# A change to a kernel

A Trainium2 kernel in raw Bass. Each change is traced through the code before it is run; then its result is given, and at the end why.

## The inputs

From the reference program:

~~~python
D_MODEL = 1024
BATCH = 1
SEQ = 1024
DEPTH = 2
N_MIXERS = 3
EPS = 1e-6
NEG_BIG = -1e30
POOL_WINDOWS = (2, 4, 8, 16)
POOL_WIDTH = 2 * D_MODEL
POOL_GROUP = POOL_WIDTH // len(POOL_WINDOWS)
ATT_GROUPS = ((128, 1), (512, 4), (2048, 16))
ATT_HEAD_DIM = 128
ATT_HEADS = D_MODEL // ATT_HEAD_DIM
ATT_WIDTH = ATT_HEADS * ATT_HEAD_DIM
ROPE_DIM = ATT_HEAD_DIM // 4
ROPE_THETA = 500000.0
RET_HEADS = 4
RET_QK_DIM = D_MODEL // RET_HEADS
RET_V_DIM = 2 * D_MODEL // RET_HEADS
RET_QK = RET_HEADS * RET_QK_DIM
RET_V = RET_HEADS * RET_V_DIM
RET_CHUNK = 128
RET_THETA = 10000.0
RET_DECAY_BASE = 5.0
N_POOL_LAYERS = len(range(0, DEPTH, N_MIXERS))
N_ATT_LAYERS = len(range(1, DEPTH, N_MIXERS))
N_RET_LAYERS = len(range(2, DEPTH, N_MIXERS))
kernel_name = "hybrid_pool_dilattn_retention_encoder"
F32 = jnp.float32
_drawn_inputs = setup_inputs
def setup_inputs(seed: int = 0) -> dict:
    key = jax.random.key(seed)
    ks = jax.random.split(key, 20)
    n_g = len(ATT_GROUPS)
    def dense(k, shape, fan_in):
        return jax.random.normal(k, shape, F32) * (fan_in ** -0.5)
    def gain(k, shape):
        return 1.0 + 0.02 * jax.random.normal(k, shape, F32)
    x = jax.random.normal(ks[0], (BATCH, SEQ, D_MODEL), F32)
    pool_norm = gain(ks[1], (N_POOL_LAYERS, D_MODEL))
    pool_w_in = dense(ks[2], (N_POOL_LAYERS, D_MODEL, 2 * POOL_WIDTH), D_MODEL)
    pool_w_group = dense(ks[3], (N_POOL_LAYERS, len(POOL_WINDOWS), POOL_GROUP, POOL_GROUP), POOL_GROUP)
    pool_scale = gain(ks[4], (N_POOL_LAYERS, POOL_WIDTH))
    pool_w_out = dense(ks[5], (N_POOL_LAYERS, POOL_WIDTH, D_MODEL), POOL_WIDTH)
    att_norm = gain(ks[6], (N_ATT_LAYERS, D_MODEL))
    att_w_in = dense(ks[7], (N_ATT_LAYERS, D_MODEL, 3 * n_g * ATT_WIDTH + ATT_WIDTH), D_MODEL)
    att_q_norm = gain(ks[8], (N_ATT_LAYERS, n_g, ATT_HEAD_DIM))
    att_k_norm = gain(ks[9], (N_ATT_LAYERS, n_g, ATT_HEAD_DIM))
    att_w_out = dense(ks[10], (N_ATT_LAYERS, ATT_WIDTH, D_MODEL), ATT_WIDTH)
    ret_norm = gain(ks[11], (N_RET_LAYERS, D_MODEL))
    ret_w_in = dense(ks[12], (N_RET_LAYERS, D_MODEL, 4 * RET_QK + 2 * RET_V), D_MODEL)
    ret_decay = (RET_DECAY_BASE + jnp.arange(RET_HEADS, dtype=F32))[None, None, :] \
        + 0.1 * jax.random.normal(ks[13], (N_RET_LAYERS, 2, RET_HEADS), F32)
    ret_w_out = dense(ks[14], (N_RET_LAYERS, RET_V, D_MODEL), RET_V)
    return {"x": x,
            "pool_norm": pool_norm, "pool_w_in": pool_w_in, "pool_w_group": pool_w_group,
            "pool_scale": pool_scale, "pool_w_out": pool_w_out,
            "att_norm": att_norm, "att_w_in": att_w_in, "att_q_norm": att_q_norm,
            "att_k_norm": att_k_norm, "att_w_out": att_w_out,
            "ret_norm": ret_norm, "ret_w_in": ret_w_in, "ret_decay": ret_decay, "ret_w_out": ret_w_out}
def setup_inputs(seed=0):
    import zlib
    import numpy as np
    out = dict(_drawn_inputs(seed))
    spreads = {}
    factors = {'pool_norm': 3.948,
     'pool_scale': 6.204,
     'att_norm': 8.0,
     'att_q_norm': 8.0,
     'att_k_norm': 8.0}
    for name, (base, spread) in spreads.items():
        noise = np.random.default_rng([zlib.crc32(name.encode()), seed]).standard_normal(out[name].shape)
        drawn = base * np.exp(spread * noise) if base else spread * noise
        out[name] = __import__('jax').numpy.asarray(drawn.astype(out[name].dtype))
    for name, factor in factors.items():
        out[name] = (out[name] * factor).astype(out[name].dtype)
    return out
~~~

## The kernel

This version passes the check below. Parts that the changes do not touch are left out, as marked.

~~~python
from contextlib import ExitStack
import concourse.bass as bass
from concourse import mybir
F32 = mybir.dt.float32
F32R = mybir.dt.float32r
I32 = mybir.dt.int32
ALU = mybir.AluOpType
ACT = mybir.ActivationFunctionType
AX_X = mybir.AxisListType.X
P = 128
EPS = 1e-6
ROPE = 32
SIDE = 64
STRIDE = (1, 4, 8)
RES = STRIDE[-1]
WINDOWS = (2, 4, 8, 16)
PAD = 8
def encoder_program(nc, x, pool_norm, pool_w_in, pool_w_group, pool_scale, pool_w_out, att_norm, att_w_in,
                    att_q_norm, att_k_norm, att_w_out, ident_d, mask0_d, mask1_d, mask2_d, cos_d, sin_d,
                    edge_d, out):
    T, D = x.shape[1], x.shape[2]
    TB, KD = T // P, D // P
    PW = pool_w_out.shape[1]
    NG = len(WINDOWS)
    GB = PW // NG // P
    HD = P
    H = D // HD
    NA = 3
    HALF = 4
    SCALE = float(HD) ** -0.5
    TPAD = T + SIDE
    KW = T + 2 * SIDE
    NCHUNK = (H // HALF) * NA
    Q, K, V, G, Z = range(5)
    CHUNKS = ((0, 0), (1, 0), (0, 1), (0, 2), (1, 1), (1, 2))
    PARTS = []
# ... lines 37 to 44 left out
    x1_d = nc.dram_tensor("x1_spill", (T, D), F32, kind="Internal").ap()
    x2_d = nc.dram_tensor("x2_spill", (TB, P, D), F32, kind="Internal").ap()
    u0_d = nc.dram_tensor("u0_spill", (H // HALF, T, HALF * HD), F32, kind="Internal").ap()
    u1_d = nc.dram_tensor("u1_spill", (H // HALF, TB, P, HALF * HD), F32, kind="Internal").ap()
    st_d = nc.dram_tensor("stat_spill", (H // HALF, T, 2 * HALF), F32, kind="Internal").ap()
# ... lines 50 to 78 left out
    for c, part in PARTS:
# ... lines 80 to 86 left out
    NU = len(units)
    R0, R1, RAW = 4, 6, 2
    def slot(u):
        return u % R0 if u < UNITS0 else (u - UNITS0) % R1
    ctx = ExitStack()
    with ctx:
        def sb(name, shape, dt, stack=ctx):
            return stack.enter_context(nc.sbuf_tensor(name, shape, dt))
        sems = {}
        def sem(name):
            if name not in sems:
                sems[name] = ctx.enter_context(nc.semaphore(name))
            return sems[name]
# ... lines 100 to 125 left out
        with ExitStack() as l1:
# ... lines 127 to 135 left out
            with ExitStack() as lq:
                qn = sb("qn", [P, 2, HALF * HD], F32, lq)
                qT = sb("qT", [P, 2, HALF, P], F32, lq)
            yTh = sb("yTh", [P, 2, HALF, P], F32R, l1)
            yTl = sb("yTl", [P, 2, HALF, P], F32R, l1)
            with ExitStack() as lc:
                hold = sb("hold", [P, 2, HALF * HD], F32, lc)
                cosw = sb("cosw", [P, TB, ROPE], F32, lc)
                sinw = sb("sinw", [P, TB, ROPE], F32, lc)
            gate = sb("gate", [P, 3, HALF * HD], F32, l1)
            ropeA = sb("ropeA", [P, HALF, ROPE], F32, l1)
            ropeB = sb("ropeB", [P, HALF, ROPE], F32, l1)
            qss = sb("qss", [P, HALF], F32, l1)
            qvar = sb("qvar", [P, HALF], F32, l1)
            qrstd = sb("qrstd", [P, HALF], F32, l1)
            stat = sb("stat", [P, NA, TB, 2, HALF], F32, l1)
            st0 = sb("st0", [P, TB, 2, HALF], F32, l1)
            fac = sb("fac", [P, NA, TB, HALF], F32, l1)
            fden = sb("fden", [P, NA, TB, HALF], F32, l1)
            fmin = sb("fmin", [P, TB, HALF], F32, l1)
            pp = sb("pp", [P, 2, 256], F32, l1)
            pt = sb("pt", [P, 2, 256], F32, l1)
            vv = sb("vv", [P, TB, HALF * HD], F32, l1)
            with ExitStack() as lk:
                kT = sb("kT", [P, HALF, KW], F32, lk)
            with ExitStack() as lx:
                xb = sb("xb", [P, 4, D], F32, lx)
        pair = [ctx.enter_context(nc.psum_tensor(f"pair{i}", [P, 1024], F32)) for i in range(4)]
        def bank(i):
            return pair[i // 2][:, 512 * (i % 2):512 * (i % 2) + 512]
        def wview(u, lo):
            src, k, n = units[u]
            t = w0 if u < UNITS0 else w1
            return t[:, slot(u), 1 if lo else 0, :].rearrange("p (k c) -> p k c", k=k)
        xin = [sem(f"xin{i}") for i in range(TB)]
        raw_in = [sem(f"raw_in{i}") for i in range(RAW)]
        w_hi, w_lo, w_lo_pool, w_used = sem("w_hi"), sem("w_lo"), sem("w_lo_pool"), sem("w_used")
# ... lines 173 to 185 left out
        qn_done, rope_done, qt_done, qkT_done, v_done = (sem("qn_done"), sem("rope_done"), sem("qt_done"),
                                                         sem("qkT_done"), sem("v_done"))
        s_done, masked, p_done, ptr_done, pt_ready, pv_done, u_evac = (
            sem("s_done"), sem("masked"), sem("p_done"), sem("ptr_done"), sem("pt_ready"), sem("pv_done"),
            sem("u_evac"))
# ... lines 191 to 194 left out
        th_done, gate_ready, y_ready = sem("th_done"), sem("gate_ready"), sem("y_ready")
# ... lines 196 to 214 left out
        before = {}
# ... lines 216 to 242 left out
        def mask_of(g, b):
            if g == 0:
                return mask0[:, 0 if b == 0 else (2 if b == TB - 1 else 1), :]
            return mask1[:, b // 4, :] if g == 1 else mask2[:, :]
        def value_blocks(g, b):
            if g == 0:
                return [(b - 1) % TB, b]
            return [b % 4, b % 4 + 4] if g == 1 else [b]
        def key_count(g):
            return P if g == 2 else 2 * P
        def keys(g, b, h):
            if g == 0:
                return kT[:, h, P * b:P * b + 2 * P].rearrange("p (v c) -> p v c", c=P)
            v = value_blocks(g, b)
            blocks = kT[:, h, SIDE:SIDE + T].rearrange("p (v c) -> p v c", c=P)
            return blocks[:, v[0]:v[-1] + 1:max(v[-1] - v[0], 1), :]
        def natural(t, kd):
            return t[:, kd + 1, :]
        def tokens(t, kd, g, b, part, moved):
# ... lines 262 to 266 left out
            return t[:, kd, P * b:P * b + P]
        def tile_at(t):
            return *PARTS[t // TB], t % TB
        def step_of(c, part, b):
            return TB * PARTS.index((c, part)) + b
        FIRST = (0, 1, 3, 4, 5, 6, 7)
        LEAD = 5
        def tile_bank(t):
            return bank(FIRST[t % len(FIRST)] if t < 2 * TB else t % 2)
        def bank_before(t):
            return t - len(FIRST) if t < 2 * TB else t - 2
        def transposed_in(t):
            n = t - LEAD if 0 <= t - LEAD < TB else t - 2
            return n if 0 <= n < NT and tile_at(n)[1] == K and (n >= TB or t == n + LEAD) else None
        def qk_number(c, part, b):
            return 2 * TB * c + (TB if part == Q else 0) + b
        NT = len(PARTS) * TB
        NQK = NCHUNK * 2 * TB
        def attended(t):
            t -= 2
            if 0 <= t < NT and tile_at(t)[1] == Q:
                return TB * tile_at(t)[0] + t % TB
            return None
        def half_step(t, part, lag):
            for half in range(H // HALF):
                b = t - step_of(last_chunk(half), part, lag)
                if 0 <= b < TB:
                    return TB * half + b
            return None
        def half_of(c):
            return CHUNKS[c][0]
        def group(c):
            return CHUNKS[c][1]
        def row_number(t):
            return TB * half_of(tile_at(t)[0]) + t % TB
        def rows_before(c):
            return TB * (half_of(c - 1) + 1) if c and group(c - 1) == NA - 1 else 0
        def last_chunk(half):
            return CHUNKS.index((half, NA - 1))
        def chunk_of(m):
            return last_chunk(m // TB)
        def spill_number(c, b):
            return TB * [n for n in range(NCHUNK) if CHUNKS[n][1] < NA - 1].index(c) + b
        def moved_rows(t):
            return t - FOLD if t > FOLD else 0
        SPILLED = {half: TB * (half + 3) for half in range(H // HALF)}
        FOLD = step_of(1, Q, TB - 1)
        def pairs(t):
            a, z = attended(t), attended(t - 1)
            for i in range(4):
                j = 2 * (i // 2)
                if i % 2 == 0 or (a is None and z is None):
                    yield (), (), ()
                elif a is not None:
                    s, first = 4 * a + j, 4 * TB * (a // TB)
                    yield (s, s + 1), (s - 2, s - 1) if s > first else (), (s - 4, s - 3) if s > first + 2 else ()
                else:
                    s = 4 * z + 4 + j
                    yield (), (s - 2, s - 1) if j == 0 else (), (s - 4, s - 3)
        def block_at(n):
            return n // (HALF * TB), n % HALF, n // HALF % TB
        POOL_UNITS = [*range(UNITS0, UNITS0 + 4)]
        def x_pair(layer, tb):
            return pair[2 if (layer, tb) == (0, 1) else 3]
        def lo_ready(u):
# ... lines 332 to 338 left out
        def after(key):
            return unit_of[key] + R0
        def next_part(t):
            return (t // TB + 1) * 4 + UNITS0
        def early_split(t):
            steps = (3, 4) if t < TB else (3, 5)
            return next_part(t) + steps.index(t % TB) if t < NT - TB and t % TB in steps else None
        def late_split(t):
            return t == LEAD if t < TB else t < NT - TB and t % TB == TB - 1
        rowsh, rowsl = hTh[:, 1:KD + 1, :], hTl[:, 1:KD + 1, :]
# ... lines 349 to 423 left out
            def split_lo(u):
                pool.wait_ge(w_hi, u + 1)
                nc.gpsimd.tensor_tensor(lo_view(u), raw[:, u % RAW, :], hi_view(u).bitcast(F32),
                                        ALU.subtract).then_inc(w_lo_pool, 1)
# ... lines 428 to 462 left out
        def _(pe):
# ... lines 464 to 467 left out
            def transpose_x(layer, tb):
                n = layer * TB + tb
                pe.wait_ge(xn_done, n + 1)
                if tb and n > 1:
                    pe.wait_ge(hlo_done, n)
                elif layer:
                    pe.wait_ge(*released(before["x"]))
                buf = (bufU, bufS)[tb % 2]
                for kd in range(KD):
                    last = nc.tensor.transpose(x_pair(layer, tb)[:, kd * P:kd * P + P], buf[:, kd * P:kd * P + P],
                                               ident[:, :])
                last.then_inc(xt_done, 1)
# ... lines 480 to 513 left out
            X_AFTER = (3, 4, 5, 7)
# ... lines 515 to 580 left out
            def project_out(t, i):
# ... lines 582 to 586 left out
                if i == 0 or t == NT - 1:
                    if b == 0:
                        pe.wait_ge(masked, HALF * TB * (c + 1))
                        pe.wait_ge(u_evac, TB * (c + 1))
                    elif b == 1:
                        pe.wait_ge(pt_ready, HALF * TB * (c + 1))
                    else:
                        pe.wait_ge(out_ready, m - 1)
# ... lines 595 to 614 left out
            def transpose_y(m):
                c, b = chunk_of(m), m % TB
                pe.wait_ge(y_ready, m + 1)
                if b == 0:
                    pe.wait_ge(qkT_done, 2 * TB * (c + 1))
                else:
                    pe.wait_ge(ylo_done, m)
                for h in range(HALF):
                    last = nc.tensor.transpose(bank(2)[:, P * h:P * h + P], vv[:, b, HD * h:HD * h + HD], ident[:, :])
                last.then_inc(yt_done, 1)
            def transpose_qk(t):
                c, part, b = tile_at(t)
                n = qk_number(c, part, b)
                pe.wait_ge(rope_done, n + 1)
                if n:
                    pe.wait_ge(qkT_done, n)
                if part == K and b == 0 and rows_before(c):
                    pe.wait_ge(ylo_done, rows_before(c))
                for h in range(HALF):
                    last = nc.tensor.transpose(bank(2)[:, P * h:P * h + P], qn[:, n % 2, P * h:P * h + P], ident[:, :])
                last.then_inc(qt_done, 1)
            def scores(n):
                c, h, b = block_at(n)
                pe.wait_ge(qkT_done, qk_number(c, Q, b) + 1)
                if n >= 2:
                    pe.wait_ge(masked, n - 1)
                if b == 0 and h == 0 and rows_before(c):
                    pe.wait_ge(out_ready, rows_before(c))
                nc.tensor.matmul(bank(5 + n % 2)[:, 0:key_count(group(c))].rearrange("p (v c) -> p v c", c=P),
                                 qT[:, b % 2, h, :], keys(group(c), b, h), start=True, stop=True).then_inc(s_done, 1)
            def transpose_p(n):
                c, h, b = block_at(n)
                pe.wait_ge(p_done, n + 1)
                if n >= 2:
                    pe.wait_ge(pt_ready, n - 1)
                for i in range(key_count(group(c)) // P):
                    last = nc.tensor.transpose(bank(3 + n % 2)[:, P * i:P * i + P], pp[:, n % 2, P * i:P * i + P],
                                               ident[:, :])
                last.then_inc(ptr_done, 1)
            def values(n):
                c, h, b = block_at(n)
                if b == 0 and h == 0:
                    pe.wait_ge(v_done, TB * (c + 1))
                pe.wait_ge(pt_ready, n + 1)
                if h == 0 and n:
                    pe.wait_ge(u_evac, n // HALF)
                vb = value_blocks(group(c), b)
                for i, v in enumerate(vb):
                    last = nc.tensor.matmul(bank(7)[:, P * h:P * h + P], pt[:, n % 2, P * i:P * i + P],
                                            vv[:, v, HD * h:HD * h + HD], start=(i == 0), stop=(i == len(vb) - 1))
                last.then_inc(pv_done, 1)
            pe.wait_ge(o_added, 2 * TB * NG)
            for t in range(TB // 2):
                pe.wait_ge(hlo_done, TB + t + 1)
                for i in range(4):
                    project(t, i)
                transpose_x(1, TB // 2 + t)
            for t in range(TB // 2, NT):
                for i, (to_score, to_transpose, to_value) in enumerate(pairs(t)):
                    if t <= TB // 2 + 1 and i == 0:
                        pe.wait_ge(hlo_done, TB + t + 1 if t == TB // 2 else 2 * TB)
                    if tile_at(t)[1] == Z:
                        project_out(t, i)
                    else:
                        project(t, i)
                    if i == 1 and transposed_in(t) is not None:
                        transpose_qk(transposed_in(t))
                    if i == 1 and half_step(t, Z, -2) is not None:
                        transpose_y(half_step(t, Z, -2))
                    for n in to_score:
                        scores(n)
                    for n in to_transpose:
                        transpose_p(n)
                    for n in to_value:
                        values(n)
                if tile_at(t - 1)[1] == Q:
                    transpose_qk(t - 1)
        @block.vector
        def _(dve):
            steps = [0]
            def link(ins):
                steps[0] += 1
                ins.then_inc(dve_step, 1)
                dve.wait_ge(dve_step, steps[0])
            def split_lo(u):
                dve.wait_ge(w_hi, u + 1)
                nc.vector.tensor_tensor(lo_view(u), raw[:, u % RAW, :], hi_view(u).bitcast(F32),
                                        ALU.subtract).then_inc(w_lo, 1)
# ... lines 703 to 708 left out
            def norm_x(layer):
                def lows(tb):
                    n = layer * TB + tb
                    dve.wait_ge(hhi_done, n + 1)
                    nc.vector.tensor_tensor(rowsl[:, :, P * tb:P * tb + P],
                                            x_pair(layer, tb)[:, :].rearrange("p (k c) -> p k c", k=KD),
                                            rowsh[:, :, P * tb:P * tb + P].bitcast(F32), ALU.subtract).then_inc(hlo_done, 1)
                def scale(tb):
                    dve.wait_ge(rstd_done, layer * TB + tb + 1)
                    if tb >= 2:
                        dve.wait_ge(xt_done, layer * TB + tb - 1)
                    nc.vector.scalar_tensor_tensor(out=(bufU, bufS)[tb % 2][:, 0:D], in0=xs[:, tb, :],
                                                   scalar=rstd[:, tb:tb + 1], in1=bufG[:, :], op0=ALU.mult,
                                                   op1=ALU.mult).then_inc(xn_done, 1)
                def add(tb):
                    add_out(NG - 1, 1, (tb,))
# ... lines 725 to 838 left out
            def fold(g, part):
                i, g = NA * (part == K) + g, min(g, 1)
                hr = ROPE // 2
                w = wrow[:, i, :].unsqueeze(1)
                nc.vector.tensor_tensor(cosw[:, :, :], cosb[:, g, :, :], w.to_broadcast([P, TB, ROPE]), ALU.mult)
                nc.vector.tensor_tensor(sinw[:, :, 0:hr], sinb[:, g, :, 0:hr],
                                        w[:, :, hr:].to_broadcast([P, TB, hr]), ALU.mult)
                link(nc.vector.tensor_tensor(sinw[:, :, hr:], sinb[:, g, :, hr:],
                                             w[:, :, 0:hr].to_broadcast([P, TB, hr]), ALU.mult))
            def mean_square(t):
                n = qk_number(*tile_at(t))
                x4 = qn[:, n % 2, :].rearrange("p (h e) -> p h e", h=HALF)
                dve.wait_ge(qsq_done, n + 1)
                nc.vector.tensor_reduce(qss[:, :], x4, AX_X, ALU.add).then_inc(qss_done, 1)
            def norm_and_rotate(t):
                n = qk_number(*tile_at(t))
                x4 = qn[:, n % 2, :].rearrange("p (h e) -> p h e", h=HALF)
                dve.wait_ge(qrstd_done, n + 1)
                nc.vector.tensor_tensor(x4, tile_bank(t).rearrange("p (h e) -> p h e", h=HALF),
                                        qrstd[:, :].unsqueeze(2).to_broadcast([P, HALF, HD]),
                                        ALU.mult).then_inc(qn_done, 1)
                dve.wait_ge(qn_done, n + 1)
                b = t % TB
                hr = ROPE // 2
                cw, sw = cosw[:, b, :].unsqueeze(1), sinw[:, b, :].unsqueeze(1)
                nc.vector.tensor_tensor(ropeA[:, :, :], x4[:, :, 0:ROPE], cw.to_broadcast([P, HALF, ROPE]), ALU.mult)
                nc.vector.tensor_tensor(ropeB[:, :, 0:hr], x4[:, :, hr:ROPE],
                                        sw[:, :, 0:hr].to_broadcast([P, HALF, hr]), ALU.mult)
                link(nc.vector.tensor_tensor(ropeB[:, :, hr:], x4[:, :, 0:hr],
                                             sw[:, :, hr:].to_broadcast([P, HALF, hr]), ALU.mult))
                nc.vector.tensor_tensor(x4[:, :, 0:ROPE], ropeA[:, :, :], ropeB[:, :, :], ALU.add).then_inc(rope_done, 1)
            def row_max(n):
                c, h, b = block_at(n)
                g, kn = group(c), key_count(group(c))
                dve.wait_ge(s_done, n + 1)
                if n >= 2:
                    dve.wait_ge(ptr_done, n - 1)
                if b == 0 and h == 0 and g == 0 and c:
                    dve.wait_ge(st_out, 16 * half_of(c))
                elif b == 0 and h == 0 and g == 1:
                    dve.wait_ge(mask_done, 2)
                nc.vector.tensor_tensor_reduce(pp[:, n % 2, 0:kn], bank(5 + n % 2)[:, 0:kn], mask_of(g, b), -SCALE,
                                               3e38, ALU.add, ALU.min, stat[:, g, b, 0, h:h + 1]).then_inc(masked, 1)
            def take_pt(n):
                c, h, b = block_at(n)
                kn = key_count(group(c))
                dve.wait_ge(ptr_done, n + 1)
                if n >= 2:
                    dve.wait_ge(pv_done, n - 1)
                nc.vector.tensor_copy(pt[:, n % 2, 0:kn], bank(3 + n % 2)[:, 0:kn]).then_inc(pt_ready, 1)
            def factors(half):
                dve.wait_ge(st0_in, 16 * (half + 1))
                dve.wait_ge(p_done, HALF * TB * (last_chunk(half) + 1))
                link(nc.vector.tensor_tensor(fmin[:, :, :], st0[:, :, 0, :], stat[:, 1, :, 0, :], ALU.min))
                link(nc.vector.tensor_tensor(fmin[:, :, :], fmin[:, :, :], stat[:, 2, :, 0, :], ALU.min))
                nc.vector.tensor_tensor(fac[:, 0, :, :], fmin[:, :, :], st0[:, :, 0, :], ALU.subtract)
                nc.vector.tensor_tensor(fac[:, 1, :, :], fmin[:, :, :], stat[:, 1, :, 0, :], ALU.subtract)
                nc.vector.tensor_tensor(fac[:, 2, :, :], fmin[:, :, :], stat[:, 2, :, 0, :],
                                        ALU.subtract).then_inc(f_sub, 1)
                dve.wait_ge(f_exp, half + 1)
                nc.vector.tensor_tensor(fden[:, 0, :, :], fac[:, 0, :, :], st0[:, :, 1, :], ALU.mult)
                nc.vector.tensor_tensor(fden[:, 1, :, :], fac[:, 1, :, :], stat[:, 1, :, 1, :], ALU.mult)
                link(nc.vector.tensor_tensor(fden[:, 2, :, :], fac[:, 2, :, :], stat[:, 2, :, 1, :], ALU.mult))
                link(nc.vector.tensor_tensor(fmin[:, :, :], fden[:, 0, :, :], fden[:, 1, :, :], ALU.add))
                link(nc.vector.tensor_tensor(fmin[:, :, :], fmin[:, :, :], fden[:, 2, :, :], ALU.add))
                link(nc.vector.reciprocal(fmin[:, :, :], fmin[:, :, :]))
                nc.vector.scalar_tensor_tensor(out=fac[:, :, :, :].rearrange("p g b h -> p g (b h)"),
                                               in0=fac[:, :, :, :].rearrange("p g b h -> p g (b h)"), scalar=0.5,
                                               in1=fmin[:, :, :].rearrange("p b h -> p (b h)").unsqueeze(1).to_broadcast(
                                                   [P, NA, TB * HALF]), op0=ALU.mult, op1=ALU.mult).then_inc(f_ready, 1)
                dve.wait_ge(f_ready, half + 1)
            def merge(m):
# ... lines 911 to 916 left out
                nc.vector.tensor_tensor(u01, u01, fac[:, 0:2, b, :].unsqueeze(3).to_broadcast([P, 2, HALF, HD]), ALU.mult)
                link(nc.vector.tensor_tensor(u2, u2, fac[:, 2, b, :].unsqueeze(2).to_broadcast(heads), ALU.mult))
                link(nc.vector.tensor_tensor(vv[:, b, :], vv[:, b, :], ub[:, k, :], ALU.add))
                nc.vector.tensor_tensor(vv[:, b, :], vv[:, b, :], ub[:, k + 1, :], ALU.add).then_inc(merged, 1)
                dve.wait_ge(merged, m + 1)
                dve.wait_ge(gate_ready, m + 1)
                nc.vector.tensor_tensor(vv[:, b, :], vv[:, b, :], gate[:, m % 3, :], ALU.mult).then_inc(y_ready, 1)
            def take_gate(t):
                m = row_number(t)
                dve.wait_ge(th_done, m + 1)
                nc.vector.scalar_tensor_tensor(out=gate[:, m % 3, :], in0=gate[:, m % 3, :], scalar=1.0,
                                               in1=tile_bank(t), op0=ALU.add, op1=ALU.mult).then_inc(gate_ready, 1)
            def y_low(m):
                dve.wait_ge(yhi_done, m + 1)
                nc.vector.tensor_tensor(yTl[:, m % 2, :, :], bank(2).rearrange("p (h t) -> p h t", h=HALF),
                                        yTh[:, m % 2, :, :].bitcast(F32), ALU.subtract).then_inc(ylo_done, 1)
            def move_low(kd):
                if kd:
                    dve.wait_ge(lo_moved, kd)
                    dve.wait_ge(proj_done, FOLD + kd)
                nc.vector.tensor_copy(hTl[:, kd, 0:T].rearrange("p (r i) -> p r i", r=RES),
                                      hTl[:, kd + 1, 0:T].rearrange("p (i r) -> p r i", r=RES).bitcast(F32)).then_inc(
                    lo_moved, 1)
            def add_rows(t):
                b = t % TB
                m = row_number(t)
                dve.wait_ge(x1_in[m % 4], 16 * (m // 4 + 1))
                dve.wait_ge(proj_done, t + 1)
                if t == NT - 1:
                    for hf in range(2):
                        features = slice(512 * hf, 512 * hf + 512)
                        dve.wait_ge(proj_done, t + 1 + hf)
                        nc.vector.tensor_tensor(xb[:, m % 4, features], pair[3 - b % 2][:, features],
                                                xb[:, m % 4, features], ALU.add).then_inc(out_ready, 1)
                    return
                nc.vector.tensor_tensor(xb[:, m % 4, :], pair[3 - b % 2][:, :], xb[:, m % 4, :],
                                        ALU.add).then_inc(out_ready, 1)
            for t in range(NT + 1):
                c, part, b = tile_at(t - 1) if t else (0, V, 1)
                stages = []
                if part in (K, Q):
                    if b == 0:
                        fold(group(c), part)
                    stages = [mean_square, norm_and_rotate]
                elif part == Z:
                    add_rows(t - 1)
                if half_step(t, Z, -1) is not None:
                    y_low(half_step(t, Z, -1))
                if part == G:
                    take_gate(t - 1)
                for i, (to_score, to_transpose, _) in enumerate(pairs(t)):
                    if i % 2 == 0 and i // 2 < len(stages):
                        stages[i // 2](t - 1)
                    if i == 1 and FOLD <= t < FOLD + KD:
                        move_low(t - FOLD)
                    if i == 1 and t == LEAD:
                        split_lo(next_part(t) + 2)
                    for n in to_score:
                        row_max(n)
                    for n in to_transpose:
                        take_pt(n)
                    if late_split(t) and i in (2, 3) and (t > LEAD or i == 3):
                        split_lo(next_part(t) + i)
                if early_split(t) is not None:
                    split_lo(early_split(t))
                if t < NT and tile_at(t)[1:] == (G, 2):
                    factors(half_of(tile_at(t)[0]))
                if half_step(t, G, 3) is not None:
                    merge(half_step(t, G, 3))
        @block.scalar
        def _(act):
            for tb in range(2):
                act.dma_start(xs[:, tb, :], x2[P * tb:P * tb + P, :]).then_inc(xin[tb], 16)
            def split_hi(u):
                act.wait_ge(raw_in[u % RAW], 16 * (u // RAW + 1))
                if UNITS0 <= u < UNITS0 + R1:
                    act.wait_ge(m_done, GB * NG)
                elif u >= R0:
                    act.wait_ge(*unit_released(u - (R0 if u < UNITS0 else R1)))
                nc.scalar.activation(hi_view(u), raw[:, u % RAW, :], ACT.Copy).then_inc(w_hi, 1)
# ... lines 997 to 1003 left out
                def square(tb):
                    n = layer * TB + tb
                    if layer == 0:
                        act.wait_ge(xin[tb], 16)
                        if tb and tb + 2 < TB:
                            for ahead in (1, 2) if tb == 1 else (2,):
                                act.dma_start(xs[:, tb + ahead, :],
                                              x2[P * (tb + ahead):P * (tb + ahead + 1), :]).then_inc(xin[tb + ahead], 16)
                    else:
                        act.wait_ge(o_added, 2 * TB * NG - TB + tb + 1)
                        act.dma_start(x1_d[P * tb:P * tb + P, :], xs[:, tb, :]).then_inc(x1_out, 16)
                    if n:
                        act.wait_ge(sq_done, n)
                    nc.scalar.activation(squares[:, :], xs[:, tb, :], ACT.Square,
                                         accum_out=ss[:, tb:tb + 1]).then_inc(sq_done, 1)
# ... lines 1019 to 1105 left out
            def square(t):
                n = qk_number(*tile_at(t))
                act.wait_ge(proj_done, t + 1)
                if n >= 2:
                    act.wait_ge(qt_done, n - 1)
                nc.scalar.activation(qn[:, n % 2, :], tile_bank(t), ACT.Square).then_inc(qsq_done, 1)
            def take_qk(t):
                c, part, b = tile_at(t)
                n = qk_number(c, part, b)
                act.wait_ge(qt_done, n + 1)
                if part == Q:
                    if n >= 2 and TB * c + b >= 2:
                        act.wait_ge(s_done, HALF * (TB * c + b - 1))
                    dst = qT[:, b % 2, :, :]
                else:
                    if b == 0 and c:
                        act.wait_ge(s_done, HALF * TB * c)
                        if rows_before(c):
                            for i in range(4):
                                act.wait_ge(out_sent[i], 16 * (rows_before(c) // 4))
                    dst = kT[:, :, SIDE + P * b:SIDE + P * b + P]
                i = NA * (part == K) + group(c)
                nc.scalar.activation(dst, bank(2).rearrange("p (h t) -> p h t", h=HALF), ACT.Copy,
                                     scale=wcol[:, i:i + 1]).then_inc(qkT_done, 1)
            def take_v(t):
                c, part, b = tile_at(t)
                act.wait_ge(proj_done, t + 1)
                if b == 0 and c:
                    act.wait_ge(pv_done, HALF * TB * c)
                    if rows_before(c):
                        act.wait_ge(yt_done, rows_before(c))
                nc.scalar.activation(vv[:, b, :], tile_bank(t), ACT.Copy).then_inc(v_done, 1)
            def exps(n):
                c, h, b = block_at(n)
                g, kn = group(c), key_count(group(c))
                act.wait_ge(masked, n + 1)
                nc.scalar.activation(pp[:, n % 2, 0:kn], pp[:, n % 2, 0:kn], ACT.Exp, bias=stat[:, g, b, 0, h:h + 1],
                                     scale=-1.0, accum_out=stat[:, g, b, 1, h:h + 1]).then_inc(p_done, 1)
            def take_u(a):
                c, b = a // TB, a % TB
                half, g = CHUNKS[c]
                act.wait_ge(pv_done, HALF * (a + 1))
                if g == NA - 1:
                    nc.scalar.activation(vv[:, b, :], bank(7), ACT.Copy).then_inc(u_evac, 1)
                    return
                n = spill_number(c, b)
                if n == 0:
                    act.wait_ge(mask_done, 2)
                elif g == 1 and b == 0 and half:
                    act.wait_ge(merged, TB * half)
                if n >= 4:
                    act.wait_ge(u_out[n % 4], 16 * (n // 4))
                nc.scalar.activation(ub[:, n % 4, :], bank(7), ACT.Copy).then_inc(u_evac, 1)
                act.wait_ge(u_evac, a + 1)
                dst = u1_d[half, b] if g else u0_d[half, P * b:P * b + P, :]
                act.dma_start(dst, ub[:, n % 4, :]).then_inc(u_out[n % 4], 16)
            def store_stat(c):
                act.wait_ge(p_done, HALF * TB * (c + 1))
                act.dma_start(st_d[half_of(c)].rearrange("(b q) s -> q b s", q=P),
                              stat[:, 0, :, :, :].rearrange("p b s h -> p b (s h)")).then_inc(st_out, 16)
            def move_high(kd):
                if kd:
                    act.wait_ge(hi_moved, kd)
                    act.wait_ge(proj_done, FOLD + kd)
                nc.scalar.activation(hTh[:, kd, 0:T].rearrange("p (r i) -> p r i", r=RES),
                                     hTh[:, kd + 1, 0:T].rearrange("p (i r) -> p r i", r=RES).bitcast(F32),
                                     ACT.Copy).then_inc(hi_moved, 1)
            def exp_factors(half):
                act.wait_ge(f_sub, half + 1)
                nc.scalar.activation(fac[:, :, :, :], fac[:, :, :, :], ACT.Exp).then_inc(f_exp, 1)
            def take_gate(t):
                m = row_number(t)
                act.wait_ge(proj_done, t + 1)
                if m >= 3:
                    act.wait_ge(y_ready, m - 2)
                nc.scalar.activation(gate[:, m % 3, :], tile_bank(t), ACT.Tanh, scale=0.5).then_inc(th_done, 1)
            def y_high(m):
                b = m % TB
                act.wait_ge(yt_done, m + 1)
                if b >= 2:
                    act.wait_ge(proj_done, step_of(chunk_of(m), Z, b - 2) + 1)
                elif b == 0:
                    act.wait_ge(s_done, HALF * TB * (chunk_of(m) + 1))
                nc.scalar.activation(yTh[:, m % 2, :, :], bank(2).rearrange("p (h t) -> p h t", h=HALF),
                                     ACT.Copy).then_inc(yhi_done, 1)
            def load_rows(m):
                b = m % TB
                if b == 0:
                    act.wait_ge(s_done, HALF * TB * (chunk_of(m) + 1))
                if m >= 4:
                    act.wait_ge(out_sent[m % 4], 16 * (m // 4))
# ... lines 1197 to 1204 left out
                        features = slice(512 * hf, 512 * hf + 512)
                        act.wait_ge(out_ready, m + 1 + hf)
                        act.dma_start(dst[:, features], xb[:, m % 4, features]).then_inc(out_sent[m % 4], 16)
                    return
                act.dma_start(dst, xb[:, m % 4, :]).then_inc(out_sent[m % 4], 16)
            for t in range(NT + 1):
                if 2 <= t <= NT + 1 and tile_at(t - 2)[1] == Q:
                    take_qk(t - 2)
                if attended(t - 2) is not None:
                    take_u(attended(t - 2))
                if half_step(t, Z, -1) is not None:
                    y_high(half_step(t, Z, -1))
                part = tile_at(t - 1)[1] if 1 <= t <= NT else None
                if part == V:
                    take_v(t - 1)
                elif part == G:
                    take_gate(t - 1)
                elif part in (K, Q):
                    square(t - 1)
                last = late_split(t)
                if last and part != Q:
                    split_hi(next_part(t) + 2)
                if t == LEAD:
                    split_hi(next_part(t) + 3)
                if 2 <= t <= NT + 1 and tile_at(t - 2)[1] == K:
                    take_qk(t - 2)
                if last and part != Q and t > LEAD:
                    split_hi(next_part(t) + 3)
                for i, (to_score, _, _) in enumerate(pairs(t)):
                    if i == 1 and FOLD <= t < FOLD + KD:
                        move_high(t - FOLD)
                    for n in to_score:
                        exps(n)
                    if last and part == Q and i in (0, 1):
                        split_hi(next_part(t) + 2 + i)
                if attended(t) is None and attended(t - 1) is not None and group(attended(t - 1) // TB) == 0:
                    store_stat(attended(t - 1) // TB)
                if early_split(t) is not None:
                    split_hi(early_split(t))
                if t < NT and tile_at(t)[1:] == (G, 2):
                    exp_factors(half_of(tile_at(t)[0]))
# ... lines 1246 to 1255 left out
_INS = ["x", "pool_norm", "pool_w_in", "pool_w_group", "pool_scale", "pool_w_out", "att_norm", "att_w_in",
# ... lines 1257 to 1282 left out
def kernel(**inputs):
# ... lines 1284 to 1290 left out
    for name, a in given.items():
        arrays[f"in_{name}_dram"] = a
        args.append(nc.dram_tensor(f"in_{name}_dram", a.shape, mybir.dt.from_np(a.dtype), kind="ExternalInput").ap())
    shape = inputs["x"].shape
    args.append(nc.dram_tensor("out_dram", shape, F32, kind="ExternalOutput").ap())
# ... lines 1296 to 1299 left out
~~~

## The check

Each version is built for the chip and then run in the instruction-level simulator with its race detector on. The run must end, and the outputs must be finite and agree with the reference within bounds. A version can fail by a data race, a semaphore race, a deadlock, NaN or inf, wrong values, a read of memory that it has not written, or a refusal by the build. The simulator fills memory that was never written with NaN and refuses most reads of bytes that still belong to an earlier tile. The race detector takes semaphore waits and drains, with what follows from them, as order. Queue order serves between TensorE's matmuls and transposes, except in the row-tile case below; on another engine it does not order a compute instruction's write after an earlier compute instruction's read, whatever the distance. It also counts as data races, when nothing orders them, two engines on one PSUM bank and 32-partition quadrant, reads included; two matmuls from different row tiles of one tiling mode into one bank and quadrant; and two Pool instructions in which different Q7 cores both read or both write the same 16 partitions, the cores being counted from each operand's start partition. A wait on an engine's compute instruction covers its earlier compute instructions. Most reads of SBUF or PSUM bytes last written under another tensor's name are refused, padding included.

## Change 1, to the kernel above

~~~diff
--- before.py
+++ after.py
@@ -139,9 +139,9 @@
             yTh = sb("yTh", [P, 2, HALF, P], F32R, l1)
             yTl = sb("yTl", [P, 2, HALF, P], F32R, l1)
             with ExitStack() as lc:
-                hold = sb("hold", [P, 2, HALF * HD], F32, lc)
                 cosw = sb("cosw", [P, TB, ROPE], F32, lc)
                 sinw = sb("sinw", [P, TB, ROPE], F32, lc)
+                pp = sb("pp", [P, HALF, 256], F32, lc)
             gate = sb("gate", [P, 3, HALF * HD], F32, l1)
             ropeA = sb("ropeA", [P, HALF, ROPE], F32, l1)
             ropeB = sb("ropeB", [P, HALF, ROPE], F32, l1)
@@ -153,8 +153,7 @@
             fac = sb("fac", [P, NA, TB, HALF], F32, l1)
             fden = sb("fden", [P, NA, TB, HALF], F32, l1)
             fmin = sb("fmin", [P, TB, HALF], F32, l1)
-            pp = sb("pp", [P, 2, 256], F32, l1)
-            pt = sb("pt", [P, 2, 256], F32, l1)
+            pt = sb("pt", [P, HALF, 256], F32, l1)
             vv = sb("vv", [P, TB, HALF * HD], F32, l1)
             with ExitStack() as lk:
                 kT = sb("kT", [P, HALF, KW], F32, lk)
@@ -163,6 +162,8 @@
         pair = [ctx.enter_context(nc.psum_tensor(f"pair{i}", [P, 1024], F32)) for i in range(4)]
         def bank(i):
             return pair[i // 2][:, 512 * (i % 2):512 * (i % 2) + 512]
+        def head_bank(i, h):
+            return bank(i + h // 2)[:, 256 * (h % 2):256 * (h % 2) + 256]
         def wview(u, lo):
             src, k, n = units[u]
             t = w0 if u < UNITS0 else w1
@@ -311,18 +312,8 @@
             return t - FOLD if t > FOLD else 0
         SPILLED = {half: TB * (half + 3) for half in range(H // HALF)}
         FOLD = step_of(1, Q, TB - 1)
-        def pairs(t):
-            a, z = attended(t), attended(t - 1)
-            for i in range(4):
-                j = 2 * (i // 2)
-                if i % 2 == 0 or (a is None and z is None):
-                    yield (), (), ()
-                elif a is not None:
-                    s, first = 4 * a + j, 4 * TB * (a // TB)
-                    yield (s, s + 1), (s - 2, s - 1) if s > first else (), (s - 4, s - 3) if s > first + 2 else ()
-                else:
-                    s = 4 * z + 4 + j
-                    yield (), (s - 2, s - 1) if j == 0 else (), (s - 4, s - 3)
+        def heads(a):
+            return range(HALF * a, HALF * a + HALF) if a is not None else ()
         def block_at(n):
             return n // (HALF * TB), n % HALF, n // HALF % TB
         POOL_UNITS = [*range(UNITS0, UNITS0 + 4)]
@@ -636,19 +627,19 @@
             def scores(n):
                 c, h, b = block_at(n)
                 pe.wait_ge(qkT_done, qk_number(c, Q, b) + 1)
-                if n >= 2:
-                    pe.wait_ge(masked, n - 1)
+                if h == 0 and n:
+                    pe.wait_ge(masked, n)
                 if b == 0 and h == 0 and rows_before(c):
                     pe.wait_ge(out_ready, rows_before(c))
-                nc.tensor.matmul(bank(5 + n % 2)[:, 0:key_count(group(c))].rearrange("p (v c) -> p v c", c=P),
+                nc.tensor.matmul(head_bank(5, h)[:, 0:key_count(group(c))].rearrange("p (v c) -> p v c", c=P),
                                  qT[:, b % 2, h, :], keys(group(c), b, h), start=True, stop=True).then_inc(s_done, 1)
             def transpose_p(n):
                 c, h, b = block_at(n)
                 pe.wait_ge(p_done, n + 1)
-                if n >= 2:
-                    pe.wait_ge(pt_ready, n - 1)
+                if h == 0 and n:
+                    pe.wait_ge(pt_ready, n)
                 for i in range(key_count(group(c)) // P):
-                    last = nc.tensor.transpose(bank(3 + n % 2)[:, P * i:P * i + P], pp[:, n % 2, P * i:P * i + P],
+                    last = nc.tensor.transpose(head_bank(3, h)[:, P * i:P * i + P], pp[:, h, P * i:P * i + P],
                                                ident[:, :])
                 last.then_inc(ptr_done, 1)
             def values(n):
@@ -660,7 +651,7 @@
                     pe.wait_ge(u_evac, n // HALF)
                 vb = value_blocks(group(c), b)
                 for i, v in enumerate(vb):
-                    last = nc.tensor.matmul(bank(7)[:, P * h:P * h + P], pt[:, n % 2, P * i:P * i + P],
+                    last = nc.tensor.matmul(bank(7)[:, P * h:P * h + P], pt[:, h, P * i:P * i + P],
                                             vv[:, v, HD * h:HD * h + HD], start=(i == 0), stop=(i == len(vb) - 1))
                 last.then_inc(pv_done, 1)
             pe.wait_ge(o_added, 2 * TB * NG)
@@ -670,7 +661,7 @@
                     project(t, i)
                 transpose_x(1, TB // 2 + t)
             for t in range(TB // 2, NT):
-                for i, (to_score, to_transpose, to_value) in enumerate(pairs(t)):
+                for i in range(4):
                     if t <= TB // 2 + 1 and i == 0:
                         pe.wait_ge(hlo_done, TB + t + 1 if t == TB // 2 else 2 * TB)
                     if tile_at(t)[1] == Z:
@@ -681,12 +672,12 @@
                         transpose_qk(transposed_in(t))
                     if i == 1 and half_step(t, Z, -2) is not None:
                         transpose_y(half_step(t, Z, -2))
-                    for n in to_score:
-                        scores(n)
-                    for n in to_transpose:
-                        transpose_p(n)
-                    for n in to_value:
-                        values(n)
+                for n in heads(attended(t)):
+                    scores(n)
+                for n in heads(attended(t - 1)):
+                    transpose_p(n)
+                for n in heads(attended(t - 2)):
+                    values(n)
                 if tile_at(t - 1)[1] == Q:
                     transpose_qk(t - 1)
         @block.vector
@@ -871,21 +862,21 @@
                 c, h, b = block_at(n)
                 g, kn = group(c), key_count(group(c))
                 dve.wait_ge(s_done, n + 1)
-                if n >= 2:
-                    dve.wait_ge(ptr_done, n - 1)
+                if n >= HALF:
+                    dve.wait_ge(ptr_done, n - HALF + 1)
                 if b == 0 and h == 0 and g == 0 and c:
                     dve.wait_ge(st_out, 16 * half_of(c))
                 elif b == 0 and h == 0 and g == 1:
                     dve.wait_ge(mask_done, 2)
-                nc.vector.tensor_tensor_reduce(pp[:, n % 2, 0:kn], bank(5 + n % 2)[:, 0:kn], mask_of(g, b), -SCALE,
+                nc.vector.tensor_tensor_reduce(pp[:, h, 0:kn], head_bank(5, h)[:, 0:kn], mask_of(g, b), -SCALE,
                                                3e38, ALU.add, ALU.min, stat[:, g, b, 0, h:h + 1]).then_inc(masked, 1)
             def take_pt(n):
                 c, h, b = block_at(n)
                 kn = key_count(group(c))
                 dve.wait_ge(ptr_done, n + 1)
-                if n >= 2:
-                    dve.wait_ge(pv_done, n - 1)
-                nc.vector.tensor_copy(pt[:, n % 2, 0:kn], bank(3 + n % 2)[:, 0:kn]).then_inc(pt_ready, 1)
+                if n >= HALF:
+                    dve.wait_ge(pv_done, n - HALF + 1)
+                nc.vector.tensor_copy(pt[:, h, 0:kn], head_bank(3, h)[:, 0:kn]).then_inc(pt_ready, 1)
             def factors(half):
                 dve.wait_ge(st0_in, 16 * (half + 1))
                 dve.wait_ge(p_done, HALF * TB * (last_chunk(half) + 1))
@@ -920,11 +911,12 @@
                 nc.vector.tensor_tensor(vv[:, b, :], vv[:, b, :], ub[:, k + 1, :], ALU.add).then_inc(merged, 1)
                 dve.wait_ge(merged, m + 1)
                 dve.wait_ge(gate_ready, m + 1)
-                nc.vector.tensor_tensor(vv[:, b, :], vv[:, b, :], gate[:, m % 3, :], ALU.mult).then_inc(y_ready, 1)
+                nc.vector.tensor_tensor(vv[:, b, :], vv[:, b, :], gate[:, b % 3, :], ALU.mult).then_inc(y_ready, 1)
             def take_gate(t):
                 m = row_number(t)
                 dve.wait_ge(th_done, m + 1)
-                nc.vector.scalar_tensor_tensor(out=gate[:, m % 3, :], in0=gate[:, m % 3, :], scalar=1.0,
+                slot = m % TB % 3
+                nc.vector.scalar_tensor_tensor(out=gate[:, slot, :], in0=gate[:, slot, :], scalar=1.0,
                                                in1=tile_bank(t), op0=ALU.add, op1=ALU.mult).then_inc(gate_ready, 1)
             def y_low(m):
                 dve.wait_ge(yhi_done, m + 1)
@@ -953,30 +945,30 @@
                                         ALU.add).then_inc(out_ready, 1)
             for t in range(NT + 1):
                 c, part, b = tile_at(t - 1) if t else (0, V, 1)
-                stages = []
                 if part in (K, Q):
                     if b == 0:
                         fold(group(c), part)
-                    stages = [mean_square, norm_and_rotate]
+                    mean_square(t - 1)
                 elif part == Z:
                     add_rows(t - 1)
                 if half_step(t, Z, -1) is not None:
                     y_low(half_step(t, Z, -1))
                 if part == G:
                     take_gate(t - 1)
-                for i, (to_score, to_transpose, _) in enumerate(pairs(t)):
-                    if i % 2 == 0 and i // 2 < len(stages):
-                        stages[i // 2](t - 1)
-                    if i == 1 and FOLD <= t < FOLD + KD:
-                        move_low(t - FOLD)
-                    if i == 1 and t == LEAD:
+                if t == LEAD:
+                    split_lo(next_part(t) + 2)
+                for n in heads(attended(t - 1)):
+                    row_max(n)
+                if part in (K, Q):
+                    norm_and_rotate(t - 1)
+                for n in heads(attended(t - 2)):
+                    take_pt(n)
+                if FOLD <= t < FOLD + KD:
+                    move_low(t - FOLD)
+                if late_split(t):
+                    if t > LEAD:
                         split_lo(next_part(t) + 2)
-                    for n in to_score:
-                        row_max(n)
-                    for n in to_transpose:
-                        take_pt(n)
-                    if late_split(t) and i in (2, 3) and (t > LEAD or i == 3):
-                        split_lo(next_part(t) + i)
+                    split_lo(next_part(t) + 3)
                 if early_split(t) is not None:
                     split_lo(early_split(t))
                 if t < NT and tile_at(t)[1:] == (G, 2):
@@ -1139,7 +1131,7 @@
                 c, h, b = block_at(n)
                 g, kn = group(c), key_count(group(c))
                 act.wait_ge(masked, n + 1)
-                nc.scalar.activation(pp[:, n % 2, 0:kn], pp[:, n % 2, 0:kn], ACT.Exp, bias=stat[:, g, b, 0, h:h + 1],
+                nc.scalar.activation(pp[:, h, 0:kn], pp[:, h, 0:kn], ACT.Exp, bias=stat[:, g, b, 0, h:h + 1],
                                      scale=-1.0, accum_out=stat[:, g, b, 1, h:h + 1]).then_inc(p_done, 1)
             def take_u(a):
                 c, b = a // TB, a % TB
@@ -1175,10 +1167,15 @@
                 nc.scalar.activation(fac[:, :, :, :], fac[:, :, :, :], ACT.Exp).then_inc(f_exp, 1)
             def take_gate(t):
                 m = row_number(t)
+                c, _, b = tile_at(t)
                 act.wait_ge(proj_done, t + 1)
-                if m >= 3:
+                if b == 0:
+                    act.wait_ge(rope_done, 2 * TB * (c + 1))
+                elif b < 3:
+                    act.wait_ge(ptr_done, HALF * TB * (c + 1))
+                else:
                     act.wait_ge(y_ready, m - 2)
-                nc.scalar.activation(gate[:, m % 3, :], tile_bank(t), ACT.Tanh, scale=0.5).then_inc(th_done, 1)
+                nc.scalar.activation(gate[:, b % 3, :], tile_bank(t), ACT.Tanh, scale=0.5).then_inc(th_done, 1)
             def y_high(m):
                 b = m % TB
                 act.wait_ge(yt_done, m + 1)
@@ -1208,10 +1205,6 @@
                     return
                 act.dma_start(dst, xb[:, m % 4, :]).then_inc(out_sent[m % 4], 16)
             for t in range(NT + 1):
-                if 2 <= t <= NT + 1 and tile_at(t - 2)[1] == Q:
-                    take_qk(t - 2)
-                if attended(t - 2) is not None:
-                    take_u(attended(t - 2))
                 if half_step(t, Z, -1) is not None:
                     y_high(half_step(t, Z, -1))
                 part = tile_at(t - 1)[1] if 1 <= t <= NT else None
@@ -1221,22 +1214,23 @@
                     take_gate(t - 1)
                 elif part in (K, Q):
                     square(t - 1)
+                for n in heads(attended(t - 1)):
+                    exps(n)
+                if 2 <= t <= NT + 1 and tile_at(t - 2)[1] == Q:
+                    take_qk(t - 2)
+                if attended(t - 3) is not None:
+                    take_u(attended(t - 3))
+                if FOLD <= t < FOLD + KD:
+                    move_high(t - FOLD)
                 last = late_split(t)
-                if last and part != Q:
+                if last:
                     split_hi(next_part(t) + 2)
                 if t == LEAD:
                     split_hi(next_part(t) + 3)
                 if 2 <= t <= NT + 1 and tile_at(t - 2)[1] == K:
                     take_qk(t - 2)
-                if last and part != Q and t > LEAD:
+                if last and t > LEAD:
                     split_hi(next_part(t) + 3)
-                for i, (to_score, _, _) in enumerate(pairs(t)):
-                    if i == 1 and FOLD <= t < FOLD + KD:
-                        move_high(t - FOLD)
-                    for n in to_score:
-                        exps(n)
-                    if last and part == Q and i in (0, 1):
-                        split_hi(next_part(t) + 2 + i)
                 if attended(t) is None and attended(t - 1) is not None and group(attended(t - 1) // TB) == 0:
                     store_stat(attended(t - 1) // TB)
                 if early_split(t) is not None:
~~~

### Trace

1. Hunks in order.
- SBUF: `hold` goes. `pp` becomes [P, 4, 256] and moves into `lc` behind `cosw` and `sinw`. `pt` becomes [P, 4, 256].
- `head_bank(i, h)` is new: bank i + h // 2, columns 256 * (h % 2) onward.
- `pairs` goes; `heads(a)` yields the blocks 4a to 4a + 3.
- PE `scores`, `transpose_p` and `values` use head slots. The `masked` wait of `scores` and the `pt_ready` wait of `transpose_p` stand only at h == 0. All three now run after the four `project` pieces, for `attended(t)`, `attended(t - 1)` and `attended(t - 2)`.
- DVE `row_max` and `take_pt` use head slots; their reuse waits become `n - HALF + 1`. Gate slots become b % 3. The loop is reordered, with `row_max` for `attended(t - 1)` and `take_pt` for `attended(t - 2)`.
- ACT `exps` uses the head slot. `take_gate` waits on `rope_done`, `ptr_done` or `y_ready` by b. `exps` comes after `take_gate`, and `take_u` moves to `attended(t - 3)`.

2. SBUF overlay. Before, `hold` took 4096 bytes per partition, and `cosw` and `sinw` 8 * 32 * 4 = 1024 each: 6144, the size of `gate` (3 * 512 * 4). Now `cosw` and `sinw` take 2048 and `pp` 4 * 256 * 4 = 4096: again 6144. `lc` closes before `gate` is allocated, so the layout suggests that gate slot 0 lies over `cosw` and `sinw`, and slots 1 and 2 over `pp`. The new waits in `take_gate` match that. `pt` doubles by 2048 bytes while the separate `pp` of 2048 goes, so the top does not grow. Whether lines left out use `hold` cannot be told.

3. Are pp bytes written before they are read? `row_max(n)` writes `pp[:, h, 0:kn]`, and `exps(n)` waits `masked >= n + 1` before reading it. `transpose_p(n)` waits `p_done >= n + 1`. Only 0:kn is read, with 128 columns in group 2. These reads close. For reuse, `row_max(4)` waits `ptr_done >= 1`, which covers `transpose_p(0)`. `take_pt(4)` waits `pv_done >= 1`, which covers `values(0)`. Both slot reuses close.

4. PSUM for scores, first trip, a = 0. `scores(0)` writes bank 5 columns 0:256, `scores(1)` bank 5 columns 256:512, `scores(2)` and `scores(3)` bank 6. Each is a single matmul with start=True. By the Trainium skill's PSUM page, `first_mm` clears bits over the bank but not data, and no partial sum is open, so head 1 does not damage head 0's data. The operand widths are legal: 256 fp32 columns stay inside a bank.

5. Can DVE read bank 5 while PE writes it? `row_max(0)` waits `s_done >= 1`, met when `scores(0)` completes. `scores(1)` follows on PE with `qkT_done`, already met by head 0, and no `masked` wait, since `if h == 0 and n:` excludes h = 1. So PE writes columns 256:512 of bank 5 on all 128 partitions, while DVE may read columns 0:256 of bank 5 on the same partitions.

6. Does another DVE wait cover `scores(1)`? Let the DVE step be t, with a = `attended(t - 1)`. If tile t - 1 is K or Q, `mean_square(t - 1)` comes first. It waits `qsq_done`, set by ACT `square(t - 1)`, which needs `proj_done >= t`. That is `project(t - 1)` in PE step t - 1, issued before that step's scores. `square` also needs `qt_done >= n - 1`, at most the transpose of qk number n - 2. For tile t - 3 that transpose is at the end of PE step t - 2, before the scores. The V and G branches reach no later PE instruction either, and `row_max` has only `st_out` and `mask_done` besides. Nothing orders `scores(4a + 1)` against `row_max(4a)`. The reverse order is absent too, since the `masked` wait at `scores(4a)` names only earlier blocks.

7. Middle trip, a = 5: `scores(20)` waits `masked >= 20`, then `scores(21)` runs freely; `row_max(20)` waits `s_done >= 21`, while `scores(21)` raises it to 22. The same pair in bank 5 is open. Heads 2 and 3 repeat it in bank 6. Last trip, group 2: kn = 128, but head 1 still starts at column 256 of bank 5. The skill's PSUM page says that a collision goes by bank and quadrant, disjoint columns included.

8. Transposes of p. `transpose_p(0)` and `transpose_p(1)` share bank 3. `take_pt(0)` waits `ptr_done >= 1` only; `transpose_p(1)` waits `p_done >= 2` and has no `pt_ready` wait. DVE waits between them, such as `masked` work for the next block, do not name `ptr_done >= 2` in the first block. This is a second open bank pair. Bank 7 differs: `take_u` waits `pv_done >= HALF * (a + 1)`, all four heads, and `values` at h = 0 waits `u_evac`. It closes.

9. Does the ordinary pipeline go round? In step t, PE scores for `attended(t)` need `masked` for `attended(t - 1)`, from DVE step t, whose scores came in PE step t - 1. `transpose_p` needs `exps` in ACT step t. `values` needs `take_pt` in DVE step t, whose transposes came in PE step t - 1. `take_u` in ACT step t follows values in PE step t - 1. No cycle in the steady state.

10. Gate phase. The PARTS definition is left out. For the last chunk, V must precede Q, because `values` waits `v_done >= TB * (c + 1)`; a G before Q would stall on `rope_done >= 2 * TB * (c + 1)`. So G follows Q directly; let G tile 0 be t0. The last Q tile t0 - 1 is `attended(t0 + 1)`, and its `exps` stand in ACT step t0 + 2. In that step `take_gate(t0 + 1)`, b = 1, comes first and waits `ptr_done >= HALF * TB * (c + 1)`. That needs the last `transpose_p`, which needs `p_done` from `exps` later on the same queue. This is a hang, at the first gate phase reached with this order.

11. Weighing. Two faults are established. The shared-bank race of steps 5 to 7 lies in the first attended block and has no ordering edge on any schedule. The hang of step 10 is also certain, but only near the end of a last chunk's attention. The run meets the unordered bank 5 accesses of `scores(1)` and `row_max(0)` long before. The forecast is a data race by PSUM bank conflict; the hang is the second possibility, if the race were reported only after the run ends.

Verdict before the run: it fails with a data race (chance of passing: 2 in 100).

### Result

The version failed with a data race.

~~~text
PsumBankConflict: PSUM bank conflict (core 0): DVE READ(pair2) and the earlier PE WRITE(pair2) both use PSUM bank 5, partitions 0-31, and nothing orders them: the earlier instruction is PE instruction #3454 and engine DVE is only synchronized with PE instructions through #3453.
Prior Instruction I-4728 :  PE Matmult wait:S[qkT_done]>=9 out=[dt.float32@pair2_set+768:[[1024, 128], [1, 256]]] in=[dt.float32@kT_set+1152:[[4608, 128], [1, 256]], dt.float32@qT_set+128:[[1024, 128], [1, 128]]] start_tensor_calc=True stop_tensor_calc=True tile_size=(128, 128) tile_position=(0, 0)  update:S[s_done]++1
Current Instruction I-11684 : DVE TENSOR_TENSOR_REDUCE_ADD_MIN wait:S[s_done]>=1 out=[dt.float32@pp_set:[[1024, 128], [1, 256]], dt.float32@stat_set:[[192, 128], [1, 1]]] in=[dt.float32@pair2_set+512:[[1024, 128], [1, 256]], dt.float32@mask0_set:[[768, 128], [1, 256]], 300000000000000000000000000000000000000, -0.08838834764831845] isa_opcode=174 verify=True op_name=TENSOR_TENSOR_REDUCE_ADD_MIN rd1_en=True subdim=0 shape=CustomDveShape.TTSS imm2=0.0 row=1 perf_max=0 stateful=False 
~~~

## Trying a fix

Step 5 found this race: `scores(1)` writes bank 5 (PE #3454) beside `row_max(0)`, whose `s_done` wait of 1 covers only #3453. Step 8's bank 3 pair needs the same cure, and step 10's gate hang needs later `take_gate` calls on ACT and DVE.

~~~diff
--- before.py
+++ after.py
@@ -862,5 +862,5 @@
                 c, h, b = block_at(n)
                 g, kn = group(c), key_count(group(c))
-                dve.wait_ge(s_done, n + 1)
+                dve.wait_ge(s_done, n - h % 2 + 2)
                 if n >= HALF:
                     dve.wait_ge(ptr_done, n - HALF + 1)
@@ -874,5 +874,5 @@
                 c, h, b = block_at(n)
                 kn = key_count(group(c))
-                dve.wait_ge(ptr_done, n + 1)
+                dve.wait_ge(ptr_done, n - h % 2 + 2)
                 if n >= HALF:
                     dve.wait_ge(pv_done, n - HALF + 1)
@@ -954,6 +954,4 @@
                 if half_step(t, Z, -1) is not None:
                     y_low(half_step(t, Z, -1))
-                if part == G:
-                    take_gate(t - 1)
                 if t == LEAD:
                     split_lo(next_part(t) + 2)
@@ -964,4 +962,6 @@
                 for n in heads(attended(t - 2)):
                     take_pt(n)
+                if part == G:
+                    take_gate(t - 1)
                 if FOLD <= t < FOLD + KD:
                     move_low(t - FOLD)
@@ -1211,6 +1211,4 @@
                 if part == V:
                     take_v(t - 1)
-                elif part == G:
-                    take_gate(t - 1)
                 elif part in (K, Q):
                     square(t - 1)
@@ -1221,4 +1219,6 @@
                 if attended(t - 3) is not None:
                     take_u(attended(t - 3))
+                if part == G:
+                    take_gate(t - 1)
                 if FOLD <= t < FOLD + KD:
                     move_high(t - FOLD)
~~~

Each DVE reader now waits for both heads of its bank, while the h == 0 waits keep PE out until the whole block is read. In the gate phase, `row_max`, `take_pt` and `exps` come before `take_gate`, so `ptr_done` can reach its count. No new cycle shows, and no space is added. The left-out waits of `merge` and the `PARTS` order remain the risk, so a pass is likely but not certain. Chance of passing: 76 in 100.

The patched version passed the check.

The patched version passes, with both collisions gone: it cures the fault by real order. The early gate pass is given up, and with it the early start of an even head, which was there only at a chunk's first scores and last transposes. The try's "Step 8's bank 3 pair" is not open in the first block; only a block with no later one behind it needs the `take_pt` line. The hang rests on the left-out `PARTS`; no run tested those hunks alone, nor a chip the whole.

## Why change 1 failed

The deciding rule is stated by the message and by the Trainium skill's PSUM page: two engines on one bank and quadrant collide, disjoint columns included. On the chip the page gives `PSUM_COLLISION` and mostly wrong data for the reader, so a chip would be harmed when the two overlap. Before the change `bank(5 + n % 2)` gave consecutive blocks different banks, and `masked >= n - 1` freed a bank before its next write.

The trace in hindsight. The forecast of the trace was right; step 5 decided it, with step 6's search for a cover.

Step 6 is false at "The V and G branches reach no later PE instruction either": for b = 1 and 2 the G branch reaches `ptr_done >= HALF * TB * (c + 1)` through `th_done`. It is also false at "`row_max` has only `st_out` and `mask_done` besides": from n = 4 on `row_max(n)` also waits `ptr_done >= n - HALF + 1`, and past a chunk's first block the PE issues `transpose_p(n - 4)` after all four scores of the block that holds n. There the step's "Nothing orders `scores(4a + 1)` against `row_max(4a)`" is false too; at a = 0 it holds.

Step 7 is therefore false at "The same pair in bank 5 is open": `row_max(20)` waits `ptr_done >= 17`, and `transpose_p(16)` stands behind `scores(23)` on the PE queue. The same holds for its bank 6 pair and for the last trip. The score banks are open only at a block with no attended block in the step before it, such as a = 0, the one in the message.

Step 8 is false at "do not name `ptr_done >= 2` in the first block": `row_max(5)` waits `ptr_done >= 2` and `row_max(7)` waits 4, both issued before `take_pt(0)`. That cover is missing only where no later block follows, as at a chunk's end.

Step 10's hang rests on the left-out `PARTS` order and was not run; step 11 calls it "also certain". In the patched version both `take_gate` calls follow the attention work on their queues, which removes the cycle that step 10 describes.

To carry over. When several heads are packed into one PSUM bank, check that each write to that bank and quadrant is ordered before or after another engine's read there, by a wait on either side, and not only the write of the columns read. Include waits of earlier calls on the reader's queue before calling a pair open.
